# Final norm folded into the tail of the second feed-forward phase: reordered interleaving of residual adds, row transposes, scaled outputs and root steps

A Trainium2 kernel in raw Bass, reviewed for correctness before it was run.

## The reference

~~~python
import jax, jax.numpy as jnp
from jax import lax
import numpy as np
D_MODEL = 1024
BATCH = 1
SEQ = 1024
DEPTH = 2
DEC_BATCH = 8
DEC_SEQ = 16
PAST_LEN = 2048
CHUNK = 64
N_MIXERS = 2
N_RWKV = (DEPTH + 1) // 2
N_ATT = DEPTH // 2
HEAD_DIM = 64
N_HEADS = D_MODEL // HEAD_DIM
RWKV_HEAD = 64
RWKV_HEADS = D_MODEL // RWKV_HEAD
DECAY_LORA = 64
ICLR_LORA = 64
VRES_LORA = 32
GATE_LORA = 160
LEFT_CHUNKS = 8
ATT_WINDOW = LEFT_CHUNKS * CHUNK
REL_MAX_PAST = 256
REL_SIZE = REL_MAX_PAST + CHUNK
D_FF = -(-8 * D_MODEL // (3 * 256)) * 256
RMS_EPS = 1e-6
LNX_EPS = 64e-5
NEG_INF = -1e30
kernel_name = "rwkv7_chunkband_hybrid_stream_step"
def rms_norm(x, g):
    x32 = x.astype(jnp.float32)
    y = x32 * lax.rsqrt(jnp.mean(x32 * x32, axis=-1, keepdims=True) + RMS_EPS)
    return (y * g.astype(jnp.float32)).astype(x.dtype)
def swiglu_ffn(x, w_gu, w_down):
    gate, up = jnp.split(x @ w_gu, 2, axis=-1)
    return (jax.nn.silu(gate) * up) @ w_down
def rwkv7_time_mix(xn, shift, s0, v_first, p, vres):
    (mu, w_rkv, w_out, w0, w1, w2, a0, a1, a2, g1, g2, k_k, k_a, r_k, lnx_w, lnx_b) = p
    B, T, D = xn.shape
    f32 = jnp.float32
    x = xn.astype(f32)
    x_prev = jnp.concatenate([shift.astype(f32)[:, None], x[:, :-1]], axis=1)
    xx = x_prev - x
    mixed = x[None] + xx[None] * mu.astype(f32)[:, None, None, :]
    rkv = jnp.einsum('jbtd,jde->jbte', mixed[:3], w_rkv.astype(f32))
    r, k, v = rkv[0], rkv[1], rkv[2]
    w_log = -jax.nn.softplus(-(w0 + jnp.tanh(mixed[3] @ w1) @ w2)) - 0.5
    decay = jnp.exp(-jnp.exp(w_log))
    a = jax.nn.sigmoid(a0 + (mixed[4] @ a1) @ a2)
    g = jax.nn.sigmoid(mixed[5] @ g1) @ g2
    if vres is None:
        v_first = v
    else:
        v0, v1, v2 = vres
        v = v + (v_first - v) * jax.nn.sigmoid(v0 + (mixed[2] @ v1) @ v2)
    heads = lambda t: t.reshape(B, T, RWKV_HEADS, RWKV_HEAD)
    kk = heads(k * k_k)
    kk = kk / jnp.maximum(jnp.sqrt(jnp.sum(kk * kk, axis=-1, keepdims=True)), 1e-12)
    k = k * (1.0 + (a - 1.0) * k_a)
    r_h, k_h, v_h, w_h, a_h = heads(r), heads(k), heads(v), heads(decay), heads(a)
    b_h = kk * a_h
    def step(S, inp):
        r_t, w_t, k_t, v_t, na_t, b_t = inp
        sa = jnp.einsum('bhvk,bhk->bhv', S, na_t)
        S = S * w_t[:, :, None, :] + sa[..., None] * b_t[:, :, None, :] + v_t[..., None] * k_t[:, :, None, :]
        return S, jnp.einsum('bhvk,bhk->bhv', S, r_t)
    xs = (jnp.moveaxis(r_h, 1, 0), jnp.moveaxis(w_h, 1, 0), jnp.moveaxis(k_h, 1, 0),
          jnp.moveaxis(v_h, 1, 0), jnp.moveaxis(-kk, 1, 0), jnp.moveaxis(b_h, 1, 0))
    s_final, out = lax.scan(step, s0.astype(f32), xs)
    out = jnp.moveaxis(out, 0, 1)
    mean = jnp.mean(out, axis=-1, keepdims=True)
    var = jnp.mean(jnp.square(out - mean), axis=-1, keepdims=True)
    out = ((out - mean) * lax.rsqrt(var + LNX_EPS)).reshape(B, T, D) * lnx_w + lnx_b
    bonus = jnp.sum(r_h * k_h * r_k, axis=-1, keepdims=True) * v_h
    out = (out + bonus.reshape(B, T, D)) * g
    y = (out @ w_out.astype(f32)).astype(xn.dtype)
    return y, xn[:, -1], s_final.astype(xn.dtype), v_first
def split_qkv(xn, w_qkv):
    B, T, _ = xn.shape
    q, k, v = jnp.split(xn @ w_qkv, 3, axis=-1)
    shp = (B, T, N_HEADS, HEAD_DIM)
    return q.reshape(shp), k.reshape(shp), v.reshape(shp)
def band_attention(q, k, v, qpos, kpos, rel_bias):
    s = jnp.einsum('bqhd,bkhd->bhqk', q, k).astype(jnp.float32) * (HEAD_DIM ** -0.5)
    rel = jnp.clip(qpos[:, None] - kpos[None, :], -(CHUNK - 1), REL_MAX_PAST) + (CHUNK - 1)
    s = s + rel_bias.astype(jnp.float32)[:, rel][None]
    qc, kc = qpos // CHUNK, kpos // CHUNK
    allowed = (kpos[None, :] >= 0) & (kc[None, :] <= qc[:, None]) & (kc[None, :] >= qc[:, None] - LEFT_CHUNKS)
    s = jnp.where(allowed[None, None], s, NEG_INF)
    p = jax.nn.softmax(s, axis=-1)
    return jnp.einsum('bhqk,bkhd->bqhd', p.astype(v.dtype), v)
def chunk_attention_prompt(xn, w_qkv, w_out, rel_bias):
    B, S, D = xn.shape
    q, k, v = split_qkv(xn, w_qkv)
    pad = ATT_WINDOW
    band = pad + CHUNK
    kp = jnp.pad(k, ((0, 0), (pad, 0), (0, 0), (0, 0)))
    vp = jnp.pad(v, ((0, 0), (pad, 0), (0, 0), (0, 0)))
    def one_chunk(c):
        start = c * CHUNK
        qc = lax.dynamic_slice_in_dim(q, start, CHUNK, axis=1)
        kc = lax.dynamic_slice_in_dim(kp, start, band, axis=1)
        vc = lax.dynamic_slice_in_dim(vp, start, band, axis=1)
        qpos = start + jnp.arange(CHUNK, dtype=jnp.int32)
        kpos = start - pad + jnp.arange(band, dtype=jnp.int32)
        return band_attention(qc, kc, vc, qpos, kpos, rel_bias)
    out = lax.map(one_chunk, jnp.arange(S // CHUNK, dtype=jnp.int32))
    out = jnp.moveaxis(out, 0, 1).reshape(B, S, D)
    rows = min(ATT_WINDOW, S)
    return out @ w_out, k[:, S - rows:], v[:, S - rows:]
def chunk_attention_sample(xn, ck, cv, w_qkv, w_out, rel_bias):
    B, T, D = xn.shape
    q, k, v = split_qkv(xn, w_qkv)
    W = ck.shape[1]
    keys = jnp.concatenate([ck.astype(k.dtype), k], axis=1)
    vals = jnp.concatenate([cv.astype(v.dtype), v], axis=1)
    qpos = PAST_LEN + jnp.arange(T, dtype=jnp.int32)
    kpos = PAST_LEN - W + jnp.arange(W + T, dtype=jnp.int32)
    out = band_attention(q, keys, vals, qpos, kpos, rel_bias).reshape(B, T, D)
    return out @ w_out, k, v
def setup_inputs(seed: int = 0) -> dict:
    key = jax.random.key(seed)
    ks = iter(jax.random.split(key, 48))
    f32 = jnp.float32
    def nrm(shape, scale):
        return scale * jax.random.normal(next(ks), shape, f32)
    def unif(shape, lo, hi):
        return jax.random.uniform(next(ks), shape, f32, minval=lo, maxval=hi)
    D, H, N = D_MODEL, RWKV_HEADS, RWKV_HEAD
    W = min(ATT_WINDOW, PAST_LEN)
    nv = max(N_RWKV - 1, 0)
    return {
        "x_prompt": nrm((BATCH, SEQ, D), 1.0),
        "x_sample": nrm((DEC_BATCH, DEC_SEQ, D), 1.0),
        "state_wkv": nrm((N_RWKV, DEC_BATCH, H, N, N), 0.2),
        "state_shift": nrm((N_RWKV, DEC_BATCH, D), 1.0),
        "cache_k": nrm((N_ATT, DEC_BATCH, W, N_HEADS, HEAD_DIM), 1.0),
        "cache_v": nrm((N_ATT, DEC_BATCH, W, N_HEADS, HEAD_DIM), 1.0),
        "norm_mix": 1.0 + nrm((DEPTH, D), 0.05),
        "norm_ffn": 1.0 + nrm((DEPTH, D), 0.05),
        "norm_final": 1.0 + nrm((D,), 0.05),
        "rwkv_mu": unif((N_RWKV, 6, D), 0.0, 1.0),
        "rwkv_w_rkv": nrm((N_RWKV, 3, D, D), D ** -0.5),
        "rwkv_w_out": nrm((N_RWKV, D, D), D ** -0.5),
        "rwkv_decay_w0": unif((N_RWKV, D), -6.0, 0.0),
        "rwkv_decay_w1": nrm((N_RWKV, D, DECAY_LORA), D ** -0.5),
        "rwkv_decay_w2": nrm((N_RWKV, DECAY_LORA, D), 0.1 * DECAY_LORA ** -0.5),
        "rwkv_iclr_a0": nrm((N_RWKV, D), 0.5),
        "rwkv_iclr_a1": nrm((N_RWKV, D, ICLR_LORA), D ** -0.5),
        "rwkv_iclr_a2": nrm((N_RWKV, ICLR_LORA, D), 0.1 * ICLR_LORA ** -0.5),
        "rwkv_vres_v0": nrm((nv, D), 0.5),
        "rwkv_vres_v1": nrm((nv, D, VRES_LORA), D ** -0.5),
        "rwkv_vres_v2": nrm((nv, VRES_LORA, D), 0.1 * VRES_LORA ** -0.5),
        "rwkv_gate_g1": nrm((N_RWKV, D, GATE_LORA), D ** -0.5),
        "rwkv_gate_g2": nrm((N_RWKV, GATE_LORA, D), GATE_LORA ** -0.5),
        "rwkv_k_k": 0.85 + nrm((N_RWKV, D), 0.05),
        "rwkv_k_a": 1.0 + nrm((N_RWKV, D), 0.05),
        "rwkv_r_k": nrm((N_RWKV, H, N), 0.1),
        "rwkv_lnx_w": 1.0 + nrm((N_RWKV, D), 0.05),
        "rwkv_lnx_b": nrm((N_RWKV, D), 0.02),
        "attn_w_qkv": nrm((N_ATT, D, 3 * D), D ** -0.5),
        "attn_w_out": nrm((N_ATT, D, D), D ** -0.5),
        "attn_rel_bias": nrm((N_ATT, N_HEADS, REL_SIZE), 0.5),
        "ffn_w_gu": nrm((DEPTH, D, 2 * D_FF), D ** -0.5),
        "ffn_w_down": nrm((DEPTH, D_FF, D), D_FF ** -0.5),
    }
def reference(x_prompt, x_sample, state_wkv, state_shift, cache_k, cache_v,
              norm_mix, norm_ffn, norm_final,
              rwkv_mu, rwkv_w_rkv, rwkv_w_out, rwkv_decay_w0, rwkv_decay_w1, rwkv_decay_w2,
              rwkv_iclr_a0, rwkv_iclr_a1, rwkv_iclr_a2, rwkv_vres_v0, rwkv_vres_v1, rwkv_vres_v2,
              rwkv_gate_g1, rwkv_gate_g2, rwkv_k_k, rwkv_k_a, rwkv_r_k, rwkv_lnx_w, rwkv_lnx_b,
              attn_w_qkv, attn_w_out, attn_rel_bias, ffn_w_gu, ffn_w_down):
    B = x_prompt.shape[0]
    hp, hs = x_prompt, x_sample
    vf_p = vf_s = None
    wkv_p, shift_p, k_p, v_p = [], [], [], []
    wkv_s, shift_s, k_s, v_s = [], [], [], []
    for layer in range(DEPTH):
        xp = rms_norm(hp, norm_mix[layer])
        xs = rms_norm(hs, norm_mix[layer])
        j = layer // N_MIXERS
        if layer % N_MIXERS == 0:
            p = (rwkv_mu[j], rwkv_w_rkv[j], rwkv_w_out[j], rwkv_decay_w0[j], rwkv_decay_w1[j],
                 rwkv_decay_w2[j], rwkv_iclr_a0[j], rwkv_iclr_a1[j], rwkv_iclr_a2[j],
                 rwkv_gate_g1[j], rwkv_gate_g2[j], rwkv_k_k[j], rwkv_k_a[j], rwkv_r_k[j],
                 rwkv_lnx_w[j], rwkv_lnx_b[j])
            vres = None if j == 0 else (rwkv_vres_v0[j - 1], rwkv_vres_v1[j - 1], rwkv_vres_v2[j - 1])
            zero_shift = jnp.zeros((B, D_MODEL), xp.dtype)
            zero_state = jnp.zeros((B, RWKV_HEADS, RWKV_HEAD, RWKV_HEAD), jnp.float32)
            yp, sh_p, st_p, vf_p = rwkv7_time_mix(xp, zero_shift, zero_state, vf_p, p, vres)
            ys, sh_s, st_s, vf_s = rwkv7_time_mix(xs, state_shift[j], state_wkv[j], vf_s, p, vres)
            wkv_p.append(st_p); shift_p.append(sh_p)
            wkv_s.append(st_s); shift_s.append(sh_s)
        else:
            yp, kp_new, vp_new = chunk_attention_prompt(xp, attn_w_qkv[j], attn_w_out[j], attn_rel_bias[j])
            ys, ks_new, vs_new = chunk_attention_sample(xs, cache_k[j], cache_v[j], attn_w_qkv[j],
                                                        attn_w_out[j], attn_rel_bias[j])
            k_p.append(kp_new); v_p.append(vp_new)
            k_s.append(ks_new); v_s.append(vs_new)
        hp = hp + yp
        hs = hs + ys
        hp = hp + swiglu_ffn(rms_norm(hp, norm_ffn[layer]), ffn_w_gu[layer], ffn_w_down[layer])
        hs = hs + swiglu_ffn(rms_norm(hs, norm_ffn[layer]), ffn_w_gu[layer], ffn_w_down[layer])
    y_prompt = rms_norm(hp, norm_final)
    y_sample = rms_norm(hs, norm_final)
    return (y_prompt, y_sample,
            jnp.stack(wkv_p), jnp.stack(shift_p), jnp.stack(k_p), jnp.stack(v_p),
            jnp.stack(wkv_s), jnp.stack(shift_s), jnp.stack(k_s), jnp.stack(v_s))
_drawn_inputs = setup_inputs
def setup_inputs(seed=0):
    import zlib
    import numpy as np
    out = dict(_drawn_inputs(seed))
    spreads = {}
    factors = {'rwkv_decay_w1': 8.0, 'rwkv_decay_w2': 8.0, 'rwkv_lnx_b': 4.777}
    for name, (base, spread) in spreads.items():
        noise = np.random.default_rng([zlib.crc32(name.encode()), seed]).standard_normal(out[name].shape)
        drawn = base * np.exp(spread * noise) if base else spread * noise
        out[name] = __import__('jax').numpy.asarray(drawn.astype(out[name].dtype))
    for name, factor in factors.items():
        out[name] = (out[name] * factor).astype(out[name].dtype)
    return out
~~~

## The kernel before

This version deadlocked:

~~~text
DeadlockException: Deadlock detected!
simulate(): machine quiescent with 41 timeline(s) still parked — deadlock:
  core 0 I-33080: parked on SemWait { wait: SyncWait { sync_type: semaphore, id: 140, ant_name: Some("dve_out_ffn_1"), wait_mode: sem_ge_imm, wait_value: Some(4), wait_reg: None }, receive_overhead_ns: 0 }
  core 0 I-33242: parked on SemWait { wait: SyncWait { sync_type: semaphore, id: 127, ant_name: Some("final_squared_ffn_1"), wait_mode: sem_ge_imm, wait_value: Some(18), wait_reg: None }, receive_overhead_ns: 8 }
  core 0 I-34213: parked on DeviceAcquire { device: Engine { engine: PE, component: WAIT_STAGE }, role: OTHER, parts: DeviceParts { mask: 65535, mode: 0 } }
  core 0 I-34213: parked on SemWait { wait: SyncWait { sync_type: semaphore, id: 140, ant_name: Some("dve_out_ffn_1"), wait_mode: sem_ge_imm, wait_value: Some(4), wait_reg: None }, receive_overhead_ns: 29 }
  core 0 I-34214: parked on DeviceAcquire { device: Engine { engine: PE, component: WAIT_STAGE }, role: OTHER, parts: DeviceParts { mask: 65535, mode: 0 } }
  core 0 I-34215: parked on DeviceAcquire { device: Engine { engine: PE, component: WAIT_STAGE }, role: OTHER, parts: DeviceParts { mask: 65535, mode: 0 } }
  core 0 I-34216: parked on DeviceAcquire { device: Engine { engine: PE, component: WAIT_STAGE }, role: OTHER, parts: DeviceParts { mask: 65535, mode: 0 } }
[cut]
~~~

Parts that the change does not touch are left out, as marked.

~~~python
from contextlib import ExitStack
import numpy as np
import concourse.bass as bass
from concourse import mybir
F32 = mybir.dt.float32
F32R = mybir.dt.float32r
ALU = mybir.AluOpType
ACT = mybir.ActivationFunctionType
AX = mybir.AxisListType
P = 128
D = 1024
KB = D // P
TP = 1024
NS, TS = 8, 16
T = TP + NS * TS
CW = T // 3
DFF = 2816
HB = DFF // P
HD = 64
PAIRS = D // P
BAND = 640
CACHE = 512
SPAN = CACHE + TS
REL = 320
BARRED = 1e30
RMS_EPS = 1e-6
LNX_EPS = 64e-5
DECAY = float(np.exp(-0.5))
PROMPT_PAD = 1
TPAD = PROMPT_PAD + TP + NS * (TS + 1)
CHUNK = 64
NCH = T // CHUNK
GROUPS = [(0, 5), (5, 5), (10, 6), (16, 2)]
VEC = {n: i for i, n in enumerate(
    ["mix0", "mix1", "ffn0", "ffn1", "final", "mu0", "mu1", "mu2", "mu3", "mu4", "mu5",
     "w0", "a0", "kk", "ka", "rk", "lnw", "lnb"])}
NV = len(VEC)
NROW = NV + NS
# ... lines 39 to 76 left out
PASSES = ((0, 0), (0, 1), (1, 0))
# ... lines 78 to 85 left out
def phase_semaphores(nc, ctx, phase):
    held = []
    def sem(name):
        held.append(nc.alloc_semaphore(f"{name}_{phase}"))
# ... lines 90 to 510 left out
def mix_phase(nc, t, mem):
    JOBS = [(0, 8, "r"), (3, 1, "w"), (1, 8, "k"), (4, 1, "a"), (2, 8, "v"), (5, 2, "g")]
    FIRST = [sum(b for _, b, _ in JOBS[:j]) for j in range(len(JOBS))]
    TILES = sum(b for _, b, _ in JOBS)
    RKV = {"r": 0, "k": 1, "v": 2}
    with ExitStack() as ctx:
# ... lines 517 to 597 left out
        def _(act):
            act.sem_inc(ps_free, 2)
            def mix(j, mu):
# ... lines 601 to 614 left out
                for k in range(KB):
                    if k + 1 < KB:
                        scale(k + 1)
                    hi(k)
            def leave(j, m_lo, m_hi):
                what = JOBS[j][2]
                n0 = FIRST[j]
# ... lines 622 to 650 left out
            for j, (mu, blocks, what) in enumerate(JOBS):
                mix(j, mu)
                if j:
                    leave(j - 1, JOBS[j - 1][1] - 1, JOBS[j - 1][1])
                leave(j, 0, blocks - 1)
            leave(len(JOBS) - 1, 1, 2)
        @block.vector
        def _(dve):
# ... lines 659 to 675 left out
GMAX = max(n for _, n in GROUPS)
SLOTS = 3
PIECES = {"w", "a", "ksum", "kexp", "rk", "center", "vsum", "affine", "gate", "fin", "s0t", "ns", "nst"}
LEVELS = [5, 5, 5, 3]
NL = sum(LEVELS)
NG = len(GROUPS)
NY = NL + NG
PATTERN = ("CEABCAEEADAEACEBAEABEACAEABEADAEACAEDCAABEACBAEACCAEEADACEABEADAEADECAECACEBAEACEAABEAEBABEADAEBAEAECABAEAEAEA"
# ... lines 684 to 721 left out
def serial_items(o):
    out = []
    for g in range(NG - 1):
        out += [("step", o, (g, q, part)) for q in range(GROUPS[g][1]) for part in range(3)] + [("leave", o, g)]
    out += [(x, o, a) for x, a in (("s0t", 0), ("s0t", 1), ("fin", None), ("sw", 0), ("su", 0), ("so", 0), ("sw", 1), ("su", 1), ("ns", 0), ("so", 1))]
    return out + [("leave", o, NG - 1), ("ns", o, 1), ("nst", o, 0), ("nst", o, 1)]
def form_items(o, groups):
    return [("form", o, (g, q)) for g in groups for q in range(GROUPS[g][1])]
# ... lines 730 to 765 left out
ITEMS_ORDER, PIECE_OF = recurrence_order()
def recurrence_phase(nc, t, mem, o):
    m = recurrence_areas(mem)
    with ExitStack() as ctx:
# ... lines 770 to 789 left out
        FORM, MX, MY, WUS, OB, PIECE = 0, 2, 3, 4, 5, 6
# ... lines 791 to 868 left out
        def _(pool):
# ... lines 870 to 911 left out
            for what, pr, arg in ITEMS_ORDER:
# ... lines 913 to 944 left out
                elif what == "invert" and arg[2] == 0:
                    g, l, _ = arg
                    G = GROUPS[g][1]
# ... lines 948 to 964 left out
        def _(pe):
# ... lines 966 to 983 left out
            for key in ITEMS_ORDER:
# ... lines 985 to 1068 left out
                elif what == "step":
# ... lines 1070 to 1074 left out
                    S = m.s[:, n % 2, :]
# ... lines 1076 to 1154 left out
        def _(act):
            for key in ITEMS_ORDER:
# ... lines 1157 to 1209 left out
                elif what == "invert" and arg[2] == 0:
                    g, l, _ = arg
                    G = GROUPS[g][1]
# ... lines 1213 to 1228 left out
                elif what == "nst":
                    act.copy(m.s0[:, 4 * arg:4 * arg + 4, :], pb[:, 0:256].rearrange("p (b c) -> p b c", b=4)).then_inc(piece_free[b], 1)
                    act.wait_ge(piece_free[b], n + 1)
                    act.sem_inc(ns_out, 1)
                elif what == "leave":
                    c0, G = GROUPS[arg]
                    act.wait_ge(serial_done, chunks_after(pr, arg))
# ... lines 1236 to 1306 left out
                    g, q = arg
                    now = NCH * pr + GROUPS[g][0] + q
                    if q == 0:
                        dve.wait_ge(consts, 2)
                        slot_left(dve, pr, g)
                    dve.wait_ge(formed, now + 1)
                    dve.tensor_tensor(m.at[:, slot_of(pr, g), q, :], bank[:, FORM + now % 2, 0:320], m.mask if g < NG - 1 else m.mask16, ALU.mult).then_inc(at_ready, 1)
                elif what == "x0":
                    g = arg
                    G, gb = GROUPS[g][1], slot_of(pr, g)
                    dve.wait_ge(at_ready, chunks_after(pr, g))
                    first, eye = spread(m.level[:, 0, :], G), spread(m.eye, G)
                    chain.link(dve.tensor_tensor(m.x[:, 0:G, :], m.at[:, gb, 0:G, 256:320], first, ALU.mult))
                    dve.tensor_tensor(m.x[:, 0:G, :], m.x[:, 0:G, :], eye, ALU.add).then_inc(x_ready, 1)
                elif what == "init":
                    g = arg
                    G, gb = GROUPS[g][1], slot_of(pr, g)
                    dve.wait_ge(y0_done, NG * pr + g + 1)
                    dve.tensor_copy(m.y[:, gb, 0:G, :], bank[:, MY, 0:G * 64].rearrange("p (q c) -> p q c", q=G)).then_inc(y_ready, 1)
                elif what == "invert" and arg[2] == 1:
                    g, l, _ = arg
                    G, gb = GROUPS[g][1], slot_of(pr, g)
                    wide = lambda b: bank[:, b, 0:G * 64].rearrange("p (q c) -> p q c", q=G)
                    n = levels_before(pr, g) + l - 1
                    if l < LEVELS[g]:
                        dve.wait_ge(m2_done, n - (NG * pr + g) + 1)
                        dve.wait_ge(x_ready, n + 1)
                        dve.tensor_tensor(m.x[:, 0:G, :], wide(MX), m.x[:, 0:G, :], ALU.add).then_inc(x_ready, 1)
                    dve.wait_ge(m3_done, n + 1)
                    dve.wait_ge(y_ready, turns_before(pr, g) + l)
                    dve.tensor_tensor(m.y[:, gb, 0:G, :], wide(MY), m.y[:, gb, 0:G, :], ALU.add).then_inc(y_ready, 1)
                elif what == "step":
                    g, q, part = arg
                    n = GROUPS[g][0] + q
                    now = NCH * pr + n
                    if part == 0:
                        dve.wait_ge(w_done, now + 1)
                        dve.tensor_copy(m.w, bank[:, WUS, 0:64]).then_inc(w_ready, 1)
                    elif part == 1:
                        dve.wait_ge(u_done, now + 1)
                        if n == 0 and pr:
                            dve.wait_ge(um_ready, 2 * pr)
                        dve.tensor_copy(m.u, bank[:, WUS, 64:128]).then_inc(u_ready, 1)
                    elif n == 0:
                        dve.wait_ge(s_done, 16 * pr + 1)
                        dve.wait_ge(pc_ready, pr + 1)
                        dve.tensor_scalar(m.s[:, 1, :], bank[:, WUS, 128:192], m.pc[:, e, 0:1], None, ALU.mult).then_inc(s_ready, 1)
                    else:
                        dve.wait_ge(s_done, 16 * pr + n + 1)
                        dve.wait_ge(sp_ready, 15 * pr + n)
                        dve.scalar_tensor_tensor(m.s[:, (n + 1) % 2, :], bank[:, WUS, 128:192], m.pc[:, e, n:n + 1], m.sp, ALU.mult, ALU.add).then_inc(s_ready, 1)
                elif what == "sw":
                    now = NCH * pr + GROUPS[NG - 1][0] + arg
                    dve.wait_ge(w_done, now + 1)
                    dve.tensor_copy(m.w, bank[:, WUS, 0:64]).then_inc(w_ready, 1)
                elif what == "su":
                    now = NCH * pr + GROUPS[NG - 1][0] + arg
                    dve.wait_ge(u_done, now + 1)
                    if arg:
                        dve.wait_ge(um_ready, 2 * pr + arg)
                    dve.tensor_copy(m.u, bank[:, WUS, 64:128]).then_inc(u_ready, 1)
                elif what == "ns":
                    q = arg
                    now = NCH * pr + GROUPS[NG - 1][0] + q
                    dve.wait_ge(serial_done, now + 1)
                    st = m.s0t[:, 4 * q:4 * q + 4, :]
                    dve.tensor_tensor(st, pb[:, 0:256].rearrange("p (b c) -> p b c", b=4), st, ALU.add).then_inc(piece_free[b], 1)
                    dve.wait_ge(piece_free[b], n + 1)
                    dve.tensor_tensor(st, st, m.pc[:, e, 16 + 4 * q:20 + 4 * q].unsqueeze(2).to_broadcast((P, 4, 64)), ALU.mult).then_inc(ns_ready, 1)
def project_phase(nc, t, mem):
    with ExitStack() as ctx:
        sem = phase_semaphores(nc, ctx, "project")
        row_in, h_in, hi_done, lo_done = [sem("row_in0"), sem("row_in1")], sem("h_in"), sem("hi_done"), sem("lo_done")
        w_load, w_split, pool_chain = [sem("w_load0"), sem("w_load1")], sem("w_split"), sem("pool_chain")
        proj = OutProjection(mem, sem, mem.w8, "ffn0")
        block = ctx.enter_context(nc.Block())
        w = t["rwkv_w_out"][0].rearrange("(k p) m -> p k m", p=P)
        gu = t["ffn_w_gu"][0].rearrange("(k p) m -> p k m", p=P)
        sources = [w[:, :, m * P:(m + 1) * P] for m in range(KB)] + [gu[:, :, 0:P], gu[:, :, DFF:DFF + P]]
        targets = mem.w8 + [(mem.wsplit3[:, u, 0, :], mem.wsplit3[:, u, 1, :]) for u in range(2)]
        @block.sync
        def _(sp):
            def load(n):
                if n >= 2:
                    sp.wait_ge(w_split, n - 1)
                sp.dma_start(mem.stage[:, n % 2, :].rearrange("p (k m) -> p k m", k=KB), sources[n]).then_inc(w_load[n % 2], 16)
            load(0)
            for k in range(KB):
                if k >= 2:
                    sp.wait_ge(lo_done, k - 1)
                sp.dma_start(mem.grow[:, k % 2, :], mem.gated_dram[k * P:(k + 1) * P, :]).then_inc(row_in[k % 2], 16)
                if k == 1:
                    load(1)
            sp.dma_start(mem.H[:, :, :], mem.h_dram.rearrange("p (k n) -> p k n", k=KB)).then_inc(h_in, 16)
            for n in range(2, KB + 2):
                load(n)
        @block.gpsimd
        def _(pool):
            chain = Chain(pool, pool_chain)
            for n, (high, low) in enumerate(targets):
                pool.wait_ge(w_load[n % 2], 16 * (n // 2) + 16)
                if n == KB:
                    pool.wait_ge(lo_done, KB)
                chain.link(pool.tensor_scalar(high, mem.stage[:, n % 2, :], 1.0, None, ALU.mult))
                pool.tensor_tensor(low, mem.stage[:, n % 2, :], high.bitcast(F32), ALU.subtract).then_inc(w_split, 1)
            proj.pool(pool)
        @block.tensor
        def _(pe):
            proj.tensor(pe, lambda m: pe.wait_ge(w_split, m + 1), lambda k: pe.wait_ge(lo_done, k + 1))
        @block.scalar
        def _(act):
            for k in range(KB):
                act.wait_ge(row_in[k % 2], 16 * (k // 2) + 16)
                act.copy(mem.xs[:, 0, k, :], mem.grow[:, k % 2, :]).then_inc(hi_done, 1)
            proj.scalar(act)
        @block.vector
        def _(dve):
            for k in range(KB):
                dve.wait_ge(hi_done, k + 1)
                dve.tensor_tensor(mem.xs[:, 1, k, :], mem.grow[:, k % 2, :], mem.xs[:, 0, k, :].bitcast(F32), ALU.subtract).then_inc(lo_done, 1)
            proj.vector(dve, lambda m: dve.wait_ge(h_in, 16))
class TailNorm:
    def __init__(self, mem, sem, h_done):
        self.norm = ThirdNorm(mem, sem, "mix1", (0, 1), (0,), lambda t, k: (h_done, KB * t + k + 1), {0: 6, "sums": 7})
    def pool(self, pool):
        for t in range(2):
            for k in range(1, KB):
                self.norm.add(pool, t, k)
    def tensor(self, pe, n):
        if n == 11:
            self.norm.sums(pe, 0)
        elif n == 13:
            self.norm.spread(pe, 0)
        elif n == 21:
            self.norm.sums(pe, 1)
    def scalar(self, act):
        norm = self.norm
        for k in range(KB):
            norm.square(act, 0, k)
        norm.square(act, 1, 0)
        norm.square(act, 1, 1)
        norm.root(act, 0)
        for k in range(2, KB):
            norm.square(act, 1, k)
            norm.hi(act, 0, k - 2)
        norm.hi(act, 0, 6)
        norm.hi(act, 0, 7)
        norm.root(act, 1)
    def vector(self, dve, leave):
        norm = self.norm
        for n in range(12):
            leave(n)
        norm.inverse(dve, 0)
        leave(12)
        leave(13)
        leave(14)
        def between(k):
            leave(15 + k)
        norm.split(dve, 0, between)
        norm.inverse(dve, 1)
        leave(23)
class FinalNorm:
    def __init__(self, mem, sem, h_done, o):
        self.mem, self.o = mem, o
        self.h_done = h_done
        self.norm = ThirdNorm(mem, sem, "final", (0, 1, 2), (), lambda t, k: (h_done, KB * t + k + 1), {"sums": 6})
        self.g_ready, self.rows_turned, self.act_out, self.dve_out, self.stored = (sem(x) for x in
            ("g_ready", "rows_turned", "act_out", "dve_out", "stored"))
    def by_act(self, u):
        return u >= 12 and u % 2 == 0
    def outs(self, u):
        return sum(self.by_act(x) for x in range(u + 1)), sum(not self.by_act(x) for x in range(u + 1))
    def wait_out(self, eng, u):
        act, dve = self.outs(u)
        if self.by_act(u):
            eng.wait_ge(self.act_out, act)
        else:
            eng.wait_ge(self.dve_out, dve)
    def bank(self, u):
        return 4 + u % 2 if u < 14 else u - 14
    def pool(self, pool):
        for t in range(3):
            for k in range(1, KB):
                self.norm.add(pool, t, k)
    def turn(self, pe, u):
        mem, (i, half) = self.mem, divmod(u, 2)
        pe.wait_ge(self.g_ready, KB * (i // 3) + 4 * half + 4)
        if 2 <= u < 14:
            self.wait_out(pe, u - 2)
        elif u >= 14:
            pe.wait_ge(self.h_done, 3 * KB)
        for k in range(4):
            last = pe.transpose(mem.ps[:, self.bank(u), k * P:(k + 1) * P], mem.H[:, 4 * half + k, i * P:(i + 1) * P], mem.ident[:, :])
        last.then_inc(self.rows_turned, 1)
    def tensor(self, pe, n):
        if n in (11, 19):
            self.norm.sums(pe, n // 8 - 1)
        for u in {10: (0, 1), 14: (2, 3), 15: (4, 5), 18: (6, 7), 21: (8, 9), 22: (10, 11)}.get(n, ()):
            self.turn(pe, u)
        if n == 3 * KB - 1:
            for u in (12, 14, 16, 13, 15, 17)[:0] or range(12, 18):
                self.turn(pe, u)
            self.norm.sums(pe, 2)
    def out(self, eng, u):
        mem, (i, half) = self.mem, divmod(u, 2)
        eng.wait_ge(self.rows_turned, u + 1)
        eng.wait_ge(self.norm.rooted, i // 3 + 1)
        if i >= 6:
            eng.wait_ge(self.stored, 16 * (i - 5))
        to, frm, scale = mem.yrow[:, i % 6, 512 * half:512 * half + 512], mem.ps[:, self.bank(u), :], mem.nrms[:, i:i + 1]
        if self.by_act(u):
            eng.activation(to, frm, ACT.Copy, scale=scale).then_inc(self.act_out, 1)
        else:
            eng.tensor_scalar(to, frm, scale, None, ALU.mult).then_inc(self.dve_out, 1)
    def scalar(self, act):
        mem, norm = self.mem, self.norm
        g = VEC["final"]
        for t in range(3):
            for k in range(KB):
                norm.square(act, t, k)
                h = mem.H[:, k, norm.cols(t)]
                act.activation(h, h, ACT.Copy, scale=mem.vec[:, k, g:g + 1]).then_inc(self.g_ready, 1)
                if t and k == 2:
                    norm.root(act, t - 1)
        norm.root(act, 2)
        for u in range(12, 18):
            if self.by_act(u):
                self.out(act, u)
    def vector(self, dve, leave):
        norm = self.norm
        for n in range(12):
            leave(n)
        norm.inverse(dve, 0)
        leave(12)
        leave(13)
        for u in range(6):
            self.out(dve, u)
            if u < 5:
                leave(14 + u)
        leave(19)
        norm.inverse(dve, 1)
        leave(20)
        leave(21)
        for u in range(6, 12):
            self.out(dve, u)
            if u < 8:
                leave(16 + u)
        norm.inverse(dve, 2)
        for u in range(12, 18):
            if not self.by_act(u):
                self.out(dve, u)
    def store(self, sp):
        mem, o = self.mem, self.o
        for i in range(T // P):
            for half in range(2):
                self.wait_out(sp, 2 * i + half)
            dst = o["y_p"][0, i * P:(i + 1) * P, :] if i < TP // P else o["y_s"].rearrange("b t d -> (b t) d")
            sp.dma_start(dst, mem.yrow[:, i % 6, :]).then_inc(self.stored, 16)
        sp.wait_ge(self.stored, 16 * (T // P))
def ffn_phase(nc, t, mem, o, layer):
    TURNS = HB // 2
    with ExitStack() as ctx:
        sem = phase_semaphores(nc, ctx, f"ffn_{layer}")
        w_load = [sem(f"w_load{u}") for u in range(3)]
        w_split = sem("w_split")
        passed, pool_chain, sp_passed = sem("pool_passed"), sem("pool_chain"), sem("sp_passed")
        done, free = [sem("doneA"), sem("doneB")], [sem("freeA"), sem("freeB")]
        silu_ready, hf_ready, hh_ready, hid_ready = (sem(x) for x in ("silu_ready", "hf_ready", "hh_ready", "hid_ready"))
        norm = ThirdNorm(mem, sem, f"ffn{layer}", (2,), (2,), lambda t, k: None, {2: 6, "sums": 7})
        SHIFT = layer
        tail_done, h_done = sem("tail_done"), sem("h_done")
        after = TailNorm(mem, sem, h_done) if layer == 0 else FinalNorm(mem, sem, h_done, o)
        TAIL_BANKS = 6 if layer == 0 else 4
        block = ctx.enter_context(nc.Block())
        gu = t["ffn_w_gu"][layer].rearrange("(k p) m -> p k m", p=P)
        down = t["ffn_w_down"][layer]
        A, B = 0, 1
        BANKS = (mem.ps[:, 0:3, :], mem.ps[:, 3:6, :])
        TURN = lambda g: [("gate", g, 0, (B, 6 * g - 5)), ("down", g - 1, 0, (A, 6 * g - 4)), ("down", g - 1, 1, (B, 6 * g - 4)),
                          ("up", g, 0, (A, 6 * g - 3)), ("gate", g, 1, (A, 6 * g + 1)), ("up", g, 1, (A, 6 * g + 1))]
        FIRST = [("gate", 0, 0, None), ("up", 0, 0, None), ("gate", 0, 1, None), ("up", 0, 1, (A, 1))]
        LAST = [("down", TURNS - 1, 0, (B, 6 * TURNS - 5)), ("down", TURNS - 1, 1, (A, 6 * TURNS - 4))]
        @block.sync
        def _(sp):
            def load(n, slot, what, g, b):
                hold(sp, sp_passed, w_split, n + 1)
                if what == "down":
                    src, dst = down[bass.ds((2 * g + b) * P, P), :], mem.stage3[:, slot, :]
                else:
                    src = gu[:, :, bass.ds((2 * g + b) * P + (DFF if what == "up" else 0), P)]
                    dst = mem.stage3[:, slot, :].rearrange("p (k m) -> p k m", k=KB)
                sp.dma_start(dst, src).then_inc(w_load[slot], 16)
            for n, (what, g, b, _) in enumerate(FIRST):
                if n >= 2:
                    load(n, (n + SHIFT) % 3, what, g, b)
            with sp.Fori(1, TURNS) as g:
                for j, (what, gg, b, _) in enumerate(TURN(g)):
                    load(6 * g - 2 + j, (j + 1 + SHIFT) % 3, what, gg, b)
            for j, (what, g, b, _) in enumerate(LAST):
                load(6 * TURNS - 2 + j, (j + 1 + SHIFT) % 3, what, g, b)
            if layer == 0:
                wqkv = t["attn_w_qkv"][0].rearrange("(k p) m -> p k m", p=P)
                for n, u in ((6 * TURNS, 1), (6 * TURNS + 1, 0)):
                    hold(sp, sp_passed, w_split, n + 1)
                    sp.dma_start(mem.stage3[:, n % 3, :].rearrange("p (k m) -> p k m", k=KB), wqkv[:, :, u * D:u * D + P]).then_inc(w_load[n % 3], 16)
            else:
                after.store(sp)
        @block.gpsimd
        def _(pool):
            pool.sem_inc(w_split, 5)
            def split(slot, loads, used, chain, to=None):
                pool.wait_ge(w_load[slot], 16 * loads)
                if used is not None:
                    hold(pool, passed, done[used[0]], used[1])
                else:
                    pool.sem_inc(passed, 1)
                w = mem.wsplit3[:, slot] if to is None else to
                chain.link(pool.tensor_scalar(w[:, 0, :], mem.stage3[:, slot, :], 1.0, None, ALU.mult))
                pool.tensor_tensor(w[:, 1, :], mem.stage3[:, slot, :], w[:, 0, :].bitcast(F32), ALU.subtract).then_inc(w_split, 1)
            chain = Chain(pool, pool_chain)
            for n, (_, _, _, used) in enumerate(FIRST):
                if n >= 2:
                    split((n + SHIFT) % 3, (n - 2) // 3 + 1, used, chain)
            with pool.Fori(1, TURNS) as g:
                chain = Chain(pool, pool_chain, 6 * g - 4, 1)
                for j, (_, _, _, used) in enumerate(TURN(g)):
                    split((j + 1 + SHIFT) % 3, 2 * g + (j - 4) // 3 + 1, used, chain)
            chain = Chain(pool, pool_chain, 6 * TURNS - 4, 1)
            for j, (_, _, _, used) in enumerate(LAST):
                split((j + 1 + SHIFT) % 3, 2 * TURNS + (j - 4) // 3 + 1, used, chain)
            if layer == 0:
                split(0, 2 * TURNS, None, chain, mem.wsplit_next[:, 1])
                split(1, 2 * TURNS, (B, 6 * TURNS - 4), chain, mem.wsplit_next[:, 0])
            after.pool(pool)
        def down_banks(g, after_gate):
            for k in range(KB):
                bank = B if k % 2 == 0 else A
                yield k, bank, 6 * g - 4 + k // 2 + 1 + (1 if bank == A and after_gate else 0)
        @block.tensor
        def _(pe):
            def hidden(n, slot, bank, count):
                pe.wait_ge(w_split, n + 4)
                pe.wait_ge(free[bank], count)
                ps3, w = BANKS[bank], mem.wsplit3[:, slot]
                for k in range(KB):
                    for a, (part, xpart) in enumerate(PASSES):
                        for c in range(3):
                            last = pe.matmul(ps3[:, c, 0:CW], w[:, part, k * P:(k + 1) * P], mem.xs[:, xpart, k, c * CW:(c + 1) * CW],
                                             start=(k == 0 and a == 0), stop=(k == KB - 1 and a == 2))
                last.then_inc(done[bank], 1)
            def down_tiles(n, slots, g, after_gate):
                pe.wait_ge(w_split, n + 5)
                for k, bank, count in down_banks(g, after_gate):
                    pe.wait_ge(free[bank], count)
                    for b in range(2):
                        if k == 0:
                            pe.wait_ge(hid_ready, 2 * g + b)
                        for a, (part, xpart) in enumerate(PASSES):
                            for c in range(3):
                                last = pe.matmul(BANKS[bank][:, c, 0:CW], mem.wsplit3[:, slots[b], part, k * P:(k + 1) * P],
                                                 mem.hid[:, b, xpart, c * CW:(c + 1) * CW], start=(b == 0 and a == 0), stop=(b == 1 and a == 2))
                    last.then_inc(done[bank], 1)
            def third(n, slot, bank, c):
                if c == 0:
                    pe.wait_ge(w_split, n + 4)
                    pe.wait_ge(free[bank], 1)
                for k in range(KB):
                    if c == 2:
                        pe.wait_ge(norm.lo_done, k + 1)
                    for a, (part, xpart) in enumerate(PASSES):
                        last = pe.matmul(BANKS[bank][:, c, 0:CW], mem.wsplit3[:, slot, part, k * P:(k + 1) * P], mem.xs[:, xpart, k, c * CW:(c + 1) * CW],
                                         start=(k == 0 and a == 0), stop=(k == KB - 1 and a == 2))
                if c == 2:
                    last.then_inc(done[bank], 1)
            third(0, SHIFT, A, 0)
            third(0, SHIFT, A, 1)
            norm.sums(pe, 2)
            third(1, 1 + SHIFT, B, 0)
            norm.spread(pe, 2)
            third(1, 1 + SHIFT, B, 1)
            third(0, SHIFT, A, 2)
            third(1, 1 + SHIFT, B, 2)
            hidden(2, (2 + SHIFT) % 3, A, 2)
            hidden(3, (3 + SHIFT) % 3, B, 2)
            with pe.Fori(1, TURNS) as g:
                n = 6 * g - 2
                hidden(n, (1 + SHIFT) % 3, A, 6 * g - 3)
                down_tiles(n + 1, ((2 + SHIFT) % 3, SHIFT % 3), g, True)
                hidden(n + 3, (1 + SHIFT) % 3, B, 6 * g + 1)
                hidden(n + 4, (2 + SHIFT) % 3, A, 6 * g + 2)
                hidden(n + 5, SHIFT % 3, B, 6 * g + 2)
            pe.wait_ge(w_split, 6 * TURNS - 2 + 5)
            slots = ((1 + SHIFT) % 3, (2 + SHIFT) % 3)
            for n in range(3 * KB):
                c, k = divmod(n, KB)
                if n == 0:
                    pe.wait_ge(free[A], 6 * TURNS - 3)
                elif n == 3:
                    pe.wait_ge(free[B], 6 * TURNS - 3)
                if n >= TAIL_BANKS:
                    pe.wait_ge(h_done, n - TAIL_BANKS + 1)
                for b in range(2):
                    if n == 0:
                        pe.wait_ge(hid_ready, 2 * TURNS + b)
                    for a, (part, xpart) in enumerate(PASSES):
                        last = pe.matmul(mem.ps[:, n % TAIL_BANKS, 0:CW], mem.wsplit3[:, slots[b], part, k * P:(k + 1) * P],
                                         mem.hid[:, b, xpart, c * CW:(c + 1) * CW], start=(b == 0 and a == 0), stop=(b == 1 and a == 2))
                last.then_inc(tail_done, 1)
                after.tensor(pe, n)
        @block.scalar
        def _(act):
            act.sem_inc(free[A], 1)
            for k in range(KB):
                norm.square(act, 2, k)
            norm.root(act, 2)
            for k in range(KB):
                norm.hi(act, 2, k)
            def one(g, b, first):
                m = 2 * g + b
                act.wait_ge(done[A], 6 * g - 3 if b == 0 and not first else 6 * g + b + 1)
                act.wait_ge(hf_ready, m + 1)
                act.activation(by3(mem.sg), mem.ps[:, 0:3, 0:CW], ACT.Silu).then_inc(silu_ready, 1)
                act.wait_ge(silu_ready, m + 1)
                act.sem_inc(free[A], 1)
                act.wait_ge(hf_ready, m + 2)
                if not first:
                    act.wait_ge(done[A], 6 * g + 1)
                act.copy(mem.hid[:, b, 0, :], mem.hf).then_inc(hh_ready, 1)
            one(0, 0, True)
            one(0, 1, True)
            with act.Fori(1, TURNS) as g:
                one(g, 0, False)
                one(g, 1, False)
            after.scalar(act)
        @block.vector
        def _(dve):
            dve.sem_inc(free[B], 1)
            dve.sem_inc(hf_ready, 1)
            dve.sem_inc(hid_ready, 1)
            for k in range(1, KB):
                norm.add(dve, 2, k)
            norm.inverse(dve, 2)
            norm.split(dve, 2)
            def one(g, b):
                m = 2 * g + b
                dve.wait_ge(silu_ready, m + 1)
                dve.wait_ge(done[B], 6 * g + b + 1)
# ... lines 1754 to 1765 left out
            with dve.Fori(1, TURNS) as g:
                add(g, True)
                one(g, 0)
                one(g, 1)
            def leave(n):
                c, k = divmod(n, KB)
                h = mem.H[:, k, c * CW:(c + 1) * CW]
                dve.wait_ge(tail_done, n + 1)
                dve.tensor_tensor(h, mem.ps[:, n % TAIL_BANKS, 0:CW], h, ALU.add).then_inc(h_done, 1)
            after.vector(dve, leave)
NI = 10
STREAMS_AT = (5, 9)
ITEMS = [("streams", STREAMS_AT.index(n)) if n in STREAMS_AT else ("band", n - (n > 5)) for n in range(NI)]
QKV_TILES = 3 * PAIRS
# ... lines 1780 to 1836 left out
def attention_order():
# ... lines 1838 to 1841 left out
    rest = gemm_fill(0)
    out += [key for unit in rest for key in unit if key[0] != "LW" or key[1] > 2
            if not (key[0] == "G" and key[2] < 2) and not (key[0] == "W" and key[1] < 3)]
    for p in range(PAIRS):
# ... lines 1846 to 1848 left out
        for n in range(NI):
            N = NI * p + n
# ... lines 1851 to 1866 left out
    N = NI * PAIRS
# ... lines 1868 to 1878 left out
ATTENTION_ORDER, TURN_UNIT = attention_order()
# ... lines 1880 to 1882 left out
def attention_phase(nc, t, mem, o):
    with ExitStack() as ctx:
# ... lines 1885 to 1902 left out
        S, O_BANK, O_COL, TURN, GEMM = (0, 1024), 1, 256, 4, 6
# ... lines 1904 to 1942 left out
        def _(sp):
            for key in ATTENTION_ORDER:
                what, a = key[0], key[1]
                if what == "LW":
                    n = a
                    if n < QKV_TILES + 3 or n == QKV_TILES + KB + 1:
                        if n > 2:
                            sp.wait_ge(w_split, 4 * n)
# ... lines 1951 to 1976 left out
                elif what == "LCV":
                    e = key[2]
                    if a or e:
                        sp.wait_ge(pv_done, NI * a + STREAMS_AT[0] + 1 if e else NI * a)
                    for b in range(4):
# ... lines 1982 to 2278 left out
        def _(dve):
# ... lines 2280 to 2282 left out
            for key in ATTENTION_ORDER:
# ... lines 2284 to 2328 left out
                elif what == "C":
# ... lines 2330 to 2336 left out
                    else:
                        if p or i:
                            turned(dve, ("D", N - 4 if i else N - 6))
                        dve.tensor_copy(mem.otm[:, :], out_rows(0, P)).then_inc(o_ready, 1)
# ... lines 2341 to 2360 left out
OUTPUTS = [
# ... lines 2362 to 2365 left out
INPUTS = [
# ... lines 2367 to 2371 left out
def build(nc, t, o):
    mem = Memory()
    with ExitStack() as ctx:
        def sb(stack, name, shape, dt=F32):
            return stack.enter_context(nc.sbuf_tensor(name, shape, dt))
# ... lines 2377 to 2381 left out
        mem.ps = ctx.enter_context(nc.psum_tensor("ps", [P, 8, 512], F32))
        mem.h_dram = nc.dram_tensor("h_scratch", (P, KB * T), F32, kind="Internal").ap()
        mem.gated_dram = nc.dram_tensor("gated_scratch", (D, T), F32, kind="Internal").ap()
        mem.rkv_dram = nc.dram_tensor("rkv_scratch", (3, D, T), F32, kind="Internal").ap()
        mem.ext_dram = nc.dram_tensor("bias_scratch", (16, 768), F32, kind="Internal").ap()
        mem.tab_dram = nc.dram_tensor("bias_table", (16, P, BAND), F32, kind="Internal").ap()
# ... lines 2388 to 2411 left out
FFN_SLOTS, HID_AT, STAGE_AT, TT_AT, NORM_AT, NEXT_AT, YROW_AT = 0, 6144, 10752, 13824, 16128, 18688, 18448
# ... lines 2413 to 2503 left out
def kernel(**inputs):
# ... lines 2505 to 2508 left out
    t = {n: nc.dram_tensor(f"in_{n}", arrays[f"in_{n}"].shape, F32, kind="ExternalInput").ap() for n in INPUTS}
    o = {n: nc.dram_tensor(f"out_{n}", shape, F32, kind="ExternalOutput").ap() for n, shape in OUTPUTS}
# ... lines 2511 to 2514 left out
~~~

## The change

The last RMS norm runs inside the tail of the layer-1 feed-forward. While PE still computes the down-projection tiles, finished thirds are squared, weighted by the norm gain, transposed to token rows, scaled and stored. The change reorders the vector engine's `leave` and `out` steps to match the order in which PE turns rows. It also takes the root of the second third one block later on ACT and removes a leftover expression from PE's final loop of turns.

~~~diff
--- before.py
+++ after.py
@@ -1503,9 +1503,9 @@
             self.norm.sums(pe, n // 8 - 1)
         for u in {10: (0, 1), 14: (2, 3), 15: (4, 5), 18: (6, 7), 21: (8, 9), 22: (10, 11)}.get(n, ()):
             self.turn(pe, u)
         if n == 3 * KB - 1:
-            for u in (12, 14, 16, 13, 15, 17)[:0] or range(12, 18):
+            for u in range(12, 18):
                 self.turn(pe, u)
             self.norm.sums(pe, 2)
     def out(self, eng, u):
         mem, (i, half) = self.mem, divmod(u, 2)
@@ -1525,9 +1525,9 @@
             for k in range(KB):
                 norm.square(act, t, k)
                 h = mem.H[:, k, norm.cols(t)]
                 act.activation(h, h, ACT.Copy, scale=mem.vec[:, k, g:g + 1]).then_inc(self.g_ready, 1)
-                if t and k == 2:
+                if t and k == t + 1:
                     norm.root(act, t - 1)
         norm.root(act, 2)
         for u in range(12, 18):
             if self.by_act(u):
@@ -1538,20 +1538,20 @@
             leave(n)
         norm.inverse(dve, 0)
         leave(12)
         leave(13)
-        for u in range(6):
+        self.out(dve, 0)
+        for u in range(1, 6):
             self.out(dve, u)
-            if u < 5:
-                leave(14 + u)
+            leave(13 + u)
         leave(19)
         norm.inverse(dve, 1)
         leave(20)
         leave(21)
         for u in range(6, 12):
             self.out(dve, u)
-            if u < 8:
-                leave(16 + u)
+            if u in (7, 9):
+                leave(18 + (u + 1) // 2)
         norm.inverse(dve, 2)
         for u in range(12, 18):
             if not self.by_act(u):
                 self.out(dve, u)
~~~

## The check

The check is the build for the chip, then a run in the instruction-level simulator with its race detector on. The run must end, and the outputs must be finite and agree with the reference within bounds. The ways it can end:

A. it passes
B. a data race: two accesses to the same memory (SBUF, PSUM or DRAM) that nothing orders, a PSUM bank conflict among them
C. a semaphore race: a wait that different increments can meet, or an increment or clear that is not ordered with a wait and can change what the wait sees
D. deadlock or hang: instructions wait on each other for ever, whether the build finds the cycle, the simulator stops, or the run times out
E. NaN or inf turns up in an output or on the way
F. wrong values: finite, but they differ from the reference by more than the check allows
G. a read of memory that was never written or still holds another tile's data, or an access out of bounds
H. the build refuses the kernel: no space, an operand or instruction that the hardware rules do not allow, or a check of the builder such as low-precision accumulation
I. the chip stops the program with an error

## The review, before the run

**Old deadlock.** PE's turn 5 after tile 15 needed `dve_out` 4, but DVE placed `leave(16)` before `out(3)`. A second cycle lay behind it: turn 9 after tile 21 needs `out(7)`, while the old code ran `leave(22)` first.

**DVE order now.**
- First stretch: leave 0-11, inverse 0, leave 12-13, out 0, out 1, L14, out 2, L15, out 3, L16, out 4, L17, out 5, L18, L19.
- Second stretch: inverse 1, L20, L21, out 6, out 7, L22, out 8, out 9, L23, out 10, out 11, inverse 2, out 13, 15, 17.
- Each `leave` from 0 to 23 occurs once. `18 + (u + 1) // 2` gives 22 and 23.

**PE against DVE.**
- After tile 14, turns 2 and 3 need out 0 and out 1, both before L14.
- After tile 15, turns 4 and 5 need out 2 and out 3. Only L15 lies between them, and tile 15 is already done.
- After tile 18, turns 6 and 7 need out 4 and out 5. L17 precedes out 5, and tile 17 is done. `g_ready` 16 needs only L15.
- After tile 21, turns 8 and 9 need out 6 and out 7, which follow L21.
- After tile 22, turns 10 and 11 need out 8 and out 9, which follow L22.
- Turns 12 and 13 need out 10 and out 11, both before inverse 2.
- Tile n needs `h_done` n-3, and each such `leave` has already run or can run.

**Roots.** `k == t + 1` puts root 1 after square (2,3), which needs `h_done` 20. L19 precedes inverse 1, and the second sums follow tile 19, so this closes. Root 2 follows the sums after turn 17, which do not depend on inverse 2.

**PSUM.**
- Tail tiles use banks 0-3, and turns below 14 alternate banks 4 and 5 behind `wait_out(pe, u - 2)`.
- Turns 14-17 take banks 0-3 behind `h_done` 24.
- Bank 6 is rewritten only after turns that wait for `g_ready` 16 or 24, which ACT reaches after the preceding root.
- ACT and DVE read different banks in the last outputs.

**H.** DVE adds, ACT squares and scales in place, and PE transposes after `g_ready`. The per-third counts agree.

**Output counters.** ACT and DVE have separate counters. `outs(13)` is (1, 13) and `outs(17)` is (3, 15), matching the increments. All 9 row blocks are stored.

**Norm factors.** `out` relies on `rooted` covering the reciprocal. That class is not shown, but out 0-2 already ran before the old deadlock.

**Least trusted place: `stored` and the six `yrow` slots.** SP issues nine stores, each with `.then_inc(self.stored, 16)`, and waits only for that row's outputs, never for an earlier store. ACT and DVE then reuse slots behind `eng.wait_ge(self.stored, 16 * (i - 5))`.

For out 12 and out 13 the threshold is 16, meant to show that store 0 has finished reading slot 0. Stores 0 to 5 may all have been issued by then, so up to 96 increments are eligible. Sixteen of them can come from store 1, or from a mixture. Out 14 and 15 wait for 32 and out 16 and 17 for 48, with the same ambiguity. Only the final wait for 144 covers every store issued.

The Trainium skill's page "DMA: Bandwidth & Descriptors" says completion is not in order per issuing engine, and asks for one semaphore per in-flight slot. Other parts of this code follow that rule, with `w_load[slot]` and `row_in[k % 2]`. The deadlocked run never reached these waits, so it did not test them. If the detector treats one queue's completions as ordered, this passes.

**Numerics and layout.** Square precedes the gain scaling, transposes are fp32, 9 x 128 = 1152, and 384 is three blocks. These are sound.

Chances: A 40%, B 6%, C 42%, D 4%, E 1%, F 3%, G 2%, H 1%, I 1%.

Forecast: C

## The result

The version failed with a semaphore race.

~~~text
SemaphoreRace: Activation (I-34544) waits for semaphore $141 stored_ffn_1 >= 16, which can be met by SP (I-33077) (incremented it to 16) and also by SP (I-33092) (incremented it to 96): on hardware the wait may pass after either.
~~~

## The repair

A later version passed the same check. Against the failing version:

~~~diff
--- before.py
+++ after.py
@@ -1464,20 +1464,20 @@
             leave(15 + k)
         norm.split(dve, 0, between)
         norm.inverse(dve, 1)
         leave(23)
 class FinalNorm:
     def __init__(self, mem, sem, h_done, o):
         self.mem, self.o = mem, o
         self.h_done = h_done
         self.norm = ThirdNorm(mem, sem, "final", (0, 1, 2), (), lambda t, k: (h_done, KB * t + k + 1), {"sums": 6})
-        self.g_ready, self.rows_turned, self.act_out, self.dve_out, self.stored = (sem(x) for x in
-            ("g_ready", "rows_turned", "act_out", "dve_out", "stored"))
+        self.g_ready, self.rows_turned, self.act_out, self.dve_out = (sem(x) for x in ("g_ready", "rows_turned", "act_out", "dve_out"))
+        self.stored = [sem(f"stored{u}") for u in range(6)]
     def by_act(self, u):
         return u >= 12 and u % 2 == 0
     def outs(self, u):
         return sum(self.by_act(x) for x in range(u + 1)), sum(not self.by_act(x) for x in range(u + 1))
     def wait_out(self, eng, u):
         act, dve = self.outs(u)
         if self.by_act(u):
             eng.wait_ge(self.act_out, act)
         else:
@@ -1506,19 +1506,19 @@
         if n == 3 * KB - 1:
             for u in range(12, 18):
                 self.turn(pe, u)
             self.norm.sums(pe, 2)
     def out(self, eng, u):
         mem, (i, half) = self.mem, divmod(u, 2)
         eng.wait_ge(self.rows_turned, u + 1)
         eng.wait_ge(self.norm.rooted, i // 3 + 1)
         if i >= 6:
-            eng.wait_ge(self.stored, 16 * (i - 5))
+            eng.wait_ge(self.stored[i % 6], 16)
         to, frm, scale = mem.yrow[:, i % 6, 512 * half:512 * half + 512], mem.ps[:, self.bank(u), :], mem.nrms[:, i:i + 1]
         if self.by_act(u):
             eng.activation(to, frm, ACT.Copy, scale=scale).then_inc(self.act_out, 1)
         else:
             eng.tensor_scalar(to, frm, scale, None, ALU.mult).then_inc(self.dve_out, 1)
     def scalar(self, act):
         mem, norm = self.mem, self.norm
         g = VEC["final"]
         for t in range(3):
@@ -1555,20 +1555,21 @@
         for u in range(12, 18):
             if not self.by_act(u):
                 self.out(dve, u)
     def store(self, sp):
         mem, o = self.mem, self.o
         for i in range(T // P):
             for half in range(2):
                 self.wait_out(sp, 2 * i + half)
             dst = o["y_p"][0, i * P:(i + 1) * P, :] if i < TP // P else o["y_s"].rearrange("b t d -> (b t) d")
-            sp.dma_start(dst, mem.yrow[:, i % 6, :]).then_inc(self.stored, 16)
-        sp.wait_ge(self.stored, 16 * (T // P))
+            sp.dma_start(dst, mem.yrow[:, i % 6, :]).then_inc(self.stored[i % 6], 16)
+        for u in range(6):
+            sp.wait_ge(self.stored[u], 32 if u < 3 else 16)
 def ffn_phase(nc, t, mem, o, layer):
     TURNS = HB // 2
     with ExitStack() as ctx:
         sem = phase_semaphores(nc, ctx, f"ffn_{layer}")
         w_load = [sem(f"w_load{u}") for u in range(3)]
         w_split = sem("w_split")
         passed, pool_chain, sp_passed = sem("pool_passed"), sem("pool_chain"), sem("sp_passed")
         done, free = [sem("doneA"), sem("doneB")], [sem("freeA"), sem("freeB")]
         silu_ready, hf_ready, hh_ready, hid_ready = (sem(x) for x in ("silu_ready", "hf_ready", "hh_ready", "hid_ready"))
~~~

## Why

**The fault.** All nine stores of `FinalNorm.store` count on one semaphore: `sp.dma_start(dst, mem.yrow[:, i % 6, :]).then_inc(self.stored, 16)`. There are six `yrow` slots, so `out` protects slot reuse with `eng.wait_ge(self.stored, 16 * (i - 5))`. That wait reads a total as if it said which store had finished.

**The arithmetic.**
- ACT performs only out 12, 14 and 16 (`by_act`: `u >= 12 and u % 2 == 0`), with thresholds 16, 32 and 48. The reported wait for 16 is therefore out 12, with i = 6 and slot 0.
- It is meant to show that store 0 has finished reading slot 0.
- Before each store SP makes only two calls of `wait_out`, for that row's halves. Nothing in SP waits for an earlier store.
- Stores 0 to 5 need out 0 to 11, all on DVE, and none of those waits on `stored`. All six can be in flight when ACT reaches out 12.
- Store 6 needs out 12 itself, so it cannot have been issued. The most that can be pending is 6 x 16 = 96.

These are the two values in the message: "incremented it to 16" is the first store and "incremented it to 96" the sixth. The SP numbers, I-33077 and I-33092, are 15 apart, which fits five stores of two waits and one DMA each.

DVE's out 13 has the same threshold of 16, and out 14 to 17 repeat the pattern with 32 and 48. The tool printed only one wait, so reports for the others are not shown.

**Why it surfaced now.** The `stored` lines are the same before and after the change. In the earlier run PE's turn 5, placed after tile 15, waited for `dve_out` 4, that is out 3. DVE had `leave(16)` ahead of out 3, and `leave(16)` needs tile 16, which PE issues after turn 5. Out 12 also waits for `rows_turned` 13, so that run never reached the `stored` wait. The reordering of `leave` and `out` removed the deadlock and exposed the race without causing it.

**The repair.** `self.stored = [sem(f"stored{u}") for u in range(6)]`, with the increment on `self.stored[i % 6]` and the wait `eng.wait_ge(self.stored[i % 6], 16)`, gives each slot its own count.
- When out 12 waits on `stored[0]`, no store but store 0 can have been issued on it. Store 6, the next user, waits for out 12 and out 13, and each of these follows its own wait for 16 on `stored[0]`. The same holds for slots 1 and 2.
- No semaphore therefore has two stores in flight, and 16 can only mean the slot's first store.
- At the end SP waits for 32 on semaphores 0 to 2 and 16 on 3 to 5: 3 x 2 + 3 = 9 stores. The old final wait for 144 was sound, since it needed every increment; it changes only because the semaphore is split.

This is a cure: each wait now names the transfer that frees the slot. Every line of the repair diff belongs to it, including the one that drops "stored" from the tuple. The DVE order and the root step are untouched by it.

**Not settled.** The run does not show whether any output byte would have been wrong. The message does not show how finely the detector models the sixteen increments within one store.

## On a chip

It could do harm: the Trainium skill's page "DMA: Bandwidth & Descriptors" says a DMA's engines finish independently and that in-flight DMAs sharing a semaphore can fill one another's count. Sixteen increments could then be a mix of several stores while some engine has not yet read slot 0, and out 12 or out 13 would overwrite rows still to be stored, giving wrong values in the first row block of `y_p`. This rests on the page and the code; no chip run is shown.

## The review in hindsight

The forecast and the place were right. The deciding step was to leave the changed lines and ask what SP waits for between stores: it "waits only for that row's outputs, never for an earlier store". From that came the figure of 96 eligible increments, which the message repeats. Noting that the deadlocked run never reached these waits also kept that run from counting as evidence for them.

One statement is too strong: "Sixteen of them can come from store 1". Both stores cover 128 partitions, so each uses all 16 engines. The skill page makes the semaphore increment a strongly ordered write behind every earlier write of its engine. Store 1's increment on an engine therefore follows store 0's there, and a full sixteen from store 1 alone cannot come first. The mixture, several stores' increments from the faster engines, is the danger that stands.

The review named one way to pass: that the detector treats one queue's completions as ordered. For these stores the run shows that it does not.

## What to carry to other kernels

When several DMAs share one semaphore, count how many in total can be issued before each wait passes; if their increments together can exceed the threshold and nothing holds the later DMAs until the earlier ones have finished, the wait does not by itself show which transfers have finished. Giving each buffer slot its own semaphore is enough if the next DMA on it cannot be issued until every wait on the previous one, on each engine that has one, has passed. After a deadlock is repaired, review the waits that the stalled run never reached, since that run tested none of them. A final wait for the sum of every increment does not have this ambiguity even on a shared semaphore, provided that the count starts at zero and nothing else increments or clears it.
